# Start-up overlap, full-width normalisation in the feed-forward blocks, final scaling straight from PSUM, and staged DMA placement of the dilated-group values

A Trainium2 kernel in Tile, reviewed for correctness before it was run.

## The reference

~~~python
import math
import jax, jax.numpy as jnp
from jax import lax
import numpy as np
D_MODEL = 1024
BATCH = 1
SEQ = 512
DEPTH = 2
HEAD_DIM = 64
N_HEADS_TOTAL = D_MODEL // HEAD_DIM
N_SB_HEADS = N_HEADS_TOTAL // 4
DIL_GROUPS = ((128, 1), (512, 4), (2048, 16))
N_DIL_GROUPS = len(DIL_GROUPS)
HEADS_PER_GROUP = (N_HEADS_TOTAL - N_SB_HEADS) // N_DIL_GROUPS
N_DIL_HEADS = HEADS_PER_GROUP * N_DIL_GROUPS
D_DIL = N_DIL_HEADS * HEAD_DIM
D_DIL_OUT = HEADS_PER_GROUP * HEAD_DIM
D_SB = N_SB_HEADS * HEAD_DIM
D_IN = 3 * D_DIL + 3 * D_SB + 2 * D_MODEL
D_FF = 128 * ((8 * D_MODEL // 3 + 127) // 128)
ROPE_THETA = 500000.0
ROPE_DIM = HEAD_DIM // 4
Q_BLOCK = 128
RMS_EPS = 1e-6
kernel_name = "hybrid_dilated_stickbreaking_macaron"
def rms_norm(x, gain):
    xf = x.astype(jnp.float32)
    xf = xf * lax.rsqrt(jnp.mean(xf * xf, axis=-1, keepdims=True) + RMS_EPS)
    return (xf * gain.astype(jnp.float32)).astype(x.dtype)
def swiglu(x, w_gate, w_up, w_down):
    return (jax.nn.silu(x @ w_gate) * (x @ w_up)) @ w_down
def rope_tables(seq_len):
    pos = jnp.arange(seq_len, dtype=jnp.float32)
    inv_freq = ROPE_THETA ** (-jnp.arange(0, ROPE_DIM, 2, dtype=jnp.float32) / ROPE_DIM)
    ang = pos[:, None] * inv_freq[None, :]
    return jnp.cos(ang), jnp.sin(ang)
def apply_partial_rope(x, cos, sin):
    half = ROPE_DIM // 2
    x1 = x[..., :half]
    x2 = x[..., half:ROPE_DIM]
    c = cos.astype(x.dtype)
    s = sin.astype(x.dtype)
    return jnp.concatenate([x1 * c - x2 * s, x2 * c + x1 * s, x[..., ROPE_DIM:]], axis=-1)
def dilated_window_attention(q, k, v, window, dilation):
    B, H, T, dh = q.shape
    span = window // dilation
    unit = span * dilation
    t_pad = -(-T // unit) * unit
    n_sub = t_pad // dilation
    n_blk = n_sub // span
    def to_blocks(a):
        a = jnp.pad(a, ((0, 0), (0, 0), (0, t_pad - T), (0, 0)))
        a = a.reshape(B, H, n_sub, dilation, dh).transpose(0, 1, 3, 2, 4)
        return a.reshape(B, H, dilation, n_blk, span, dh)
    qb, kb, vb = to_blocks(q), to_blocks(k), to_blocks(v)
    def with_prev(a):
        prev = jnp.pad(a, ((0, 0), (0, 0), (0, 0), (1, 0), (0, 0), (0, 0)))[:, :, :, :-1]
        return jnp.concatenate([prev, a], axis=4)
    kw, vw = with_prev(kb), with_prev(vb)
    s = jnp.einsum('bhrnqd,bhrnkd->bhrnqk', qb, kw).astype(jnp.float32) * (dh ** -0.5)
    qi = jnp.arange(span)[:, None]
    kj = jnp.arange(2 * span)[None, :]
    dist = qi + span - kj
    band = (dist >= 0) & (dist <= span)
    blk = jnp.arange(n_blk)[:, None, None]
    valid = band[None] & ((blk > 0) | (kj >= span)[None])
    s = jnp.where(valid, s, -jnp.inf)
    m = jnp.max(s, axis=-1, keepdims=True)
    p = jnp.exp(s - m)
    denom = jnp.sum(p, axis=-1, keepdims=True)
    o = jnp.einsum('bhrnqk,bhrnkd->bhrnqd', p, vw.astype(jnp.float32)) / denom
    lse = (m + jnp.log(denom))[..., 0]
    o = o.reshape(B, H, dilation, n_sub, dh).transpose(0, 1, 3, 2, 4).reshape(B, H, t_pad, dh)[:, :, :T]
    lse = lse.reshape(B, H, dilation, n_sub).transpose(0, 1, 3, 2).reshape(B, H, t_pad)[:, :, :T]
    return o, lse
def stick_breaking_attention(q, k, v):
    B, H, T, dh = q.shape
    n_blk = T // Q_BLOCK
    qb = q.reshape(B, H, n_blk, Q_BLOCK, dh).transpose(2, 0, 1, 3, 4)
    kpos = jnp.arange(T)
    vf = v.astype(jnp.float32)
    def block(args):
        q_blk, b = args
        z = jnp.einsum('bhqd,bhkd->bhqk', q_blk, k).astype(jnp.float32) * (dh ** -0.5)
        qpos = b * Q_BLOCK + jnp.arange(Q_BLOCK)
        past = kpos[None, :] < qpos[:, None]
        log_beta = jax.nn.log_sigmoid(z)
        log_keep = jnp.where(past, jax.nn.log_sigmoid(-z), 0.0)
        after = lax.cumsum(log_keep, axis=3, reverse=True) - log_keep
        w = jnp.where(past, jnp.exp(log_beta + after), 0.0)
        return jnp.einsum('bhqk,bhkd->bhqd', w, vf)
    o = lax.map(block, (qb, jnp.arange(n_blk)))
    return o.transpose(1, 2, 0, 3, 4).reshape(B, H, T, dh).astype(q.dtype)
def hybrid_mixer(h, w_in, w_proj_dil, w_proj_sb, w_out, cos, sin):
    B, T, _ = h.shape
    proj = h @ w_in
    o1 = 3 * D_DIL
    o2 = o1 + 3 * D_SB
    o3 = o2 + D_MODEL
    qkv_d = proj[..., :o1].reshape(B, T, 3, N_DIL_HEADS, HEAD_DIM).transpose(2, 0, 3, 1, 4)
    q_d = apply_partial_rope(qkv_d[0], cos, sin)
    k_d = apply_partial_rope(qkv_d[1], cos, sin)
    v_d = qkv_d[2]
    outs, lses = [], []
    for g, (window, dilation) in enumerate(DIL_GROUPS):
        hs = slice(g * HEADS_PER_GROUP, (g + 1) * HEADS_PER_GROUP)
        o, lse = dilated_window_attention(q_d[:, hs], k_d[:, hs], v_d[:, hs], window, dilation)
        outs.append(o)
        lses.append(lse)
    w_grp = jax.nn.softmax(jnp.stack(lses, axis=0), axis=0)
    o_dil = jnp.sum(w_grp[..., None] * jnp.stack(outs, axis=0), axis=0).astype(h.dtype)
    o_dil = o_dil.transpose(0, 2, 1, 3).reshape(B, T, D_DIL_OUT)
    qkv_s = proj[..., o1:o2].reshape(B, T, 3, N_SB_HEADS, HEAD_DIM).transpose(2, 0, 3, 1, 4)
    o_sb = stick_breaking_attention(qkv_s[0], qkv_s[1], qkv_s[2])
    o_sb = o_sb.transpose(0, 2, 1, 3).reshape(B, T, D_SB)
    gate_dil = jax.nn.sigmoid(proj[..., o2:o3])
    gate_sb = jax.nn.sigmoid(proj[..., o3:])
    y = gate_dil * (o_dil @ w_proj_dil) + gate_sb * (o_sb @ w_proj_sb)
    return y @ w_out
def setup_inputs(seed: int = 0) -> dict:
    key = jax.random.key(seed)
    ks = jax.random.split(key, 16)
    f32 = jnp.float32
    def dense(k, shape, fan_in):
        return jax.random.normal(k, shape, f32) * (fan_in ** -0.5)
    def gain(k, shape):
        return 1.0 + 0.05 * jax.random.normal(k, shape, f32)
    return {
        "x": jax.random.normal(ks[0], (BATCH, SEQ, D_MODEL), f32),
        "norm_ffn1": gain(ks[1], (DEPTH, D_MODEL)),
        "ffn1_w_gate": dense(ks[2], (DEPTH, D_MODEL, D_FF), D_MODEL),
        "ffn1_w_up": dense(ks[3], (DEPTH, D_MODEL, D_FF), D_MODEL),
        "ffn1_w_down": dense(ks[4], (DEPTH, D_FF, D_MODEL), D_FF),
        "norm_mix": gain(ks[5], (DEPTH, D_MODEL)),
        "w_in": dense(ks[6], (DEPTH, D_MODEL, D_IN), D_MODEL),
        "w_proj_dil": dense(ks[7], (DEPTH, D_DIL_OUT, D_MODEL), D_DIL_OUT),
        "w_proj_sb": dense(ks[8], (DEPTH, D_SB, D_MODEL), D_SB),
        "w_out": dense(ks[9], (DEPTH, D_MODEL, D_MODEL), D_MODEL),
        "norm_ffn2": gain(ks[10], (DEPTH, D_MODEL)),
        "ffn2_w_gate": dense(ks[11], (DEPTH, D_MODEL, D_FF), D_MODEL),
        "ffn2_w_up": dense(ks[12], (DEPTH, D_MODEL, D_FF), D_MODEL),
        "ffn2_w_down": dense(ks[13], (DEPTH, D_FF, D_MODEL), D_FF),
        "norm_final": gain(ks[14], (D_MODEL,)),
    }
def reference(x, norm_ffn1, ffn1_w_gate, ffn1_w_up, ffn1_w_down, norm_mix, w_in,
              w_proj_dil, w_proj_sb, w_out, norm_ffn2, ffn2_w_gate, ffn2_w_up,
              ffn2_w_down, norm_final):
    T = x.shape[1]
    cos, sin = rope_tables(T)
    for l in range(DEPTH):
        x = x + 0.5 * swiglu(rms_norm(x, norm_ffn1[l]), ffn1_w_gate[l], ffn1_w_up[l], ffn1_w_down[l])
        x = x + hybrid_mixer(rms_norm(x, norm_mix[l]), w_in[l], w_proj_dil[l], w_proj_sb[l],
                             w_out[l], cos, sin)
        x = x + 0.5 * swiglu(rms_norm(x, norm_ffn2[l]), ffn2_w_gate[l], ffn2_w_up[l], ffn2_w_down[l])
    return rms_norm(x, norm_final)
_drawn_inputs = setup_inputs
def setup_inputs(seed=0):
    import zlib
    import numpy as np
    out = dict(_drawn_inputs(seed))
    spreads = {}
    factors = {}
    for name, (base, spread) in spreads.items():
        noise = np.random.default_rng([zlib.crc32(name.encode()), seed]).standard_normal(out[name].shape)
        drawn = base * np.exp(spread * noise) if base else spread * noise
        out[name] = __import__('jax').numpy.asarray(drawn.astype(out[name].dtype))
    for name, factor in factors.items():
        out[name] = (out[name] * factor).astype(out[name].dtype)
    return out
~~~

## The kernel before

This version passed the check below.

~~~python
import math
from contextlib import ExitStack
import concourse.bass as bass
import concourse.tile as tile
from concourse import mybir
from concourse.masks import make_identity
from concourse._compat import with_exitstack
F32 = mybir.dt.float32
F32R = mybir.dt.float32r
AF = mybir.ActivationFunctionType
ALU = mybir.AluOpType
PSUM = bass.MemoryType.PSUM
P = 128
D = 1024
T = 512
KD = D // P
FF = 128 * ((8 * D // 3 + 127) // 128)
NF = FF // P
NT = T // P
HD = 64
EPS = 1e-6
NEG = -3.0e38
SBNEG = -1.0e30
SC = HD ** -0.5
SIGM, SQRT, LNEXP = "sigmoid_and_others", "sqrt_and_others", "natural_log_exp_and_others"
CB = 8
QB = 4
TAIL = 2
HELD = KD
HT = T // 2
GATES = {(0, 0): (), (0, 1): (0, 1), (0, 2): (), (0, 3): (), (1, 0): (2, 3), (1, 1): (), (1, 2): (), (1, 3): (4, 5, 6, 7)}
OTAGS = {"os0": ("os0h", "os0l"), "os1": ("os1h", "os1l"), "od0": ("vs_0", "vs_1"), "od1": ("vs_2", "vs_3")}
class Weights:
    AHEAD = 2
    def __init__(self, nc, raw, split, hold, w):
        self.nc, self.raw, self.split, self.hold, self.w = nc, raw, split, hold, w
        self.nq = w.shape[0] * (CB // QB)
        self.pos = 0
        self.ready = {}
        self.done = 0
        self.chunk = None
    def fill(self, q):
        nc = self.nc
        while self.done <= q and self.done < self.nq:
            c, part = divmod(self.done, CB // QB)
            if part == 0:
                self.chunk = self.raw.tile([P, CB * P], F32, name="wraw", tag="wraw")
                step = P if c == 0 else CB * P
                for o in range(0, CB * P, step * QB):
                    e = min(o + step * QB, CB * P)
                    nc.sync.dma_start(self.chunk[:, o:e], self.w[c, :, o:e])
            src = self.chunk[:, part * QB * P:(part + 1) * QB * P]
            i = self.done - (self.nq - HELD)
            if i < 0:
                hi = self.split.tile([P, QB * P], F32R, name="whi", tag="whi")
                lo = self.split.tile([P, QB * P], F32R, name="wlo", tag="wlo")
            else:
                hi = self.hold.tile([P, QB * P], F32R, name="whi", tag=f"xh{i}")
                lo = self.hold.tile([P, QB * P], F32R, name="wlo", tag=f"xl{i}")
            nc.scalar.copy(hi, src)
            nc.vector.tensor_sub(lo, src, hi.bitcast(F32))
            self.ready[self.done] = (hi, lo)
            self.done += 1
    def quarter(self):
        q = self.pos // QB
        self.fill(q + self.AHEAD)
        self.pos += QB
        return self.ready.pop(q)
    def block(self):
        q, i = divmod(self.pos, QB)
        self.fill(q + self.AHEAD)
        hi, lo = self.ready[q]
        if i == QB - 1:
            self.ready.pop(q)
        self.pos += 1
        return hi[:, i * P:(i + 1) * P], lo[:, i * P:(i + 1) * P]
def nat_to_perm(ap):
    return ap.rearrange("p (r j m) -> p j r m", r=4, j=NT, m=32)
def nat_view(ap):
    return ap.rearrange("p (j r m) -> p j r m", j=NT, r=4, m=32)
@with_exitstack
def trunk(ctx, tc, xin, win, gains, rope, masks, out, depth):
    nc = tc.nc
    def pool(stack, name, bufs=1, **kw):
        return stack.enter_context(tc.tile_pool(name=name, bufs=bufs, reuse_waits="tile", **kw))
    const = pool(ctx, "const")
    xpool = pool(ctx, "xpool")
    hpool = pool(ctx, "hpool")
    rawp = pool(ctx, "rawp", 2)
    splitp = pool(ctx, "splitp", 4)
    npool = pool(ctx, "npool")
    dram = pool(ctx, "dram", KD, space=bass.MemoryType.DRAM)
    psum = pool(ctx, "psum", 2, space=PSUM)
    def bank(tag):
        return psum.tile([P, 512], F32, name="ps_" + tag, tag=tag)
    nc.scalar.preload_act_table_set(SIGM)
    gain = const.tile([P, gains.shape[1]], F32, name="gain")
    nc.sync.dma_start(gain, gains)
    weights = Weights(nc, rawp, splitp, hpool, win)
    xs = []
    for k in range(KD):
        t = xpool.tile([P, T], F32, name=f"x{k}", tag=f"x{k}")
        nc.sync.dma_start(t, xin[k])
        xs.append(t)
        if k == 0:
            weights.fill(0)
    ident = const.tile([P, P], F32, name="ident")
    make_identity(nc, ident)
    ones = const.tile([P, 1], F32, name="ones")
    nc.vector.memset(ones, 1.0)
    def mm3(ps, w, v, start, stop):
        nc.tensor.matmul(ps, w[0], v[0], start=start, stop=False, skip_group_check=True)
        nc.tensor.matmul(ps, w[0], v[1], start=False, stop=False, skip_group_check=True)
        nc.tensor.matmul(ps, w[1], v[0], start=False, stop=stop, skip_group_check=True)
    def project(ps, acts):
        n = len(acts)
        for i, v in enumerate(acts):
            mm3(ps, weights.block(), v, i == 0, i == n - 1)
    def load_table(after, name):
        if name is None:
            return after
        with tc.issue_after(after.ins):
            return nc.scalar.preload_act_table_set(name)
    class Norm:
        def __init__(self, g, table=None):
            self.g = g * KD
            self.table = table
            last = table is None
            self.last = last
            self.h = [None] * KD
            self.rb = None
            self.acc = None
            self.rest = []
        def feed(self, k):
            self.scale(k)
            self.square(k)
        def scale(self, k):
            x = xs[k]
            gk = gain[:, self.g + k:self.g + k + 1]
            if not self.last:
                hi = hpool.tile([P, T], F32R, name=f"xh{k}", tag=f"xh{k}")
                lo = hpool.tile([P, T], F32R, name=f"xl{k}", tag=f"xl{k}")
                nc.scalar.activation(hi, x, AF.Copy, bias=0.0, scale=gk)
                nc.vector.scalar_tensor_tensor(lo, x, gk, hi.bitcast(F32), ALU.mult, ALU.subtract)
                self.h[k] = (hi, lo)
        def square(self, k, c=slice(0, T)):
            x = xs[k][:, c]
            if self.acc is None:
                self.acc = npool.tile([P, T], F32, name="acc", tag="acc")
                nc.scalar.activation(self.acc, x, AF.Square, bias=0.0, scale=1.0)
            else:
                sq = npool.tile([P, T], F32, name="sq", tag="sq")
                nc.scalar.activation(sq[:, c], x, AF.Square, bias=0.0, scale=1.0)
                if k < KD - 1 or not self.last:
                    nc.vector.tensor_add(self.acc[:, c], self.acc[:, c], sq[:, c])
                else:
                    self.rest = [sq]
            if self.last:
                nc.scalar.activation(x, x, AF.Copy, bias=0.0, scale=gain[:, self.g + k:self.g + k + 1])
        def finish(self, j0=0, j1=NT):
            n = j1 - j0
            ps = bank("s")
            for i, sq in enumerate([self.acc] + self.rest):
                for j in range(n):
                    nc.tensor.matmul(ps[:, j:j + 1], sq[:, (j0 + j) * P:(j0 + j + 1) * P], ones[:, 0:1],
                                     start=i + j == 0, stop=i == len(self.rest), skip_group_check=True)
            ms, rt, r0, a = [npool.tile([P, NT], F32, name=t, tag=t)[:, :n] for t in ("ms", "rt", "r0", "ra")]
            nc.vector.tensor_scalar(ms, ps[:, 0:n], 1.0 / D, EPS, ALU.mult, ALU.add)
            sq = nc.scalar.activation(a, ms, AF.Sqrt, bias=0.0, scale=1.0)
            load_table(sq, self.table)
            nc.vector.reciprocal(r0, a)
            nc.vector.tensor_mul(a, r0, r0)
            nc.vector.scalar_tensor_tensor(a, a, -0.5, ms, ALU.mult, ALU.mult)
            nc.vector.scalar_tensor_tensor(rt, a, 1.5, r0, ALU.add, ALU.mult)
            pb = bank("s")
            for j in range(n):
                nc.tensor.matmul(pb[:, j * P:(j + 1) * P], rt[:, j:j + 1].to_broadcast([P, P]), ident,
                                 start=True, stop=True, skip_group_check=True)
            rb = npool.tile([P, T], F32, name="rb", tag="rb", bufs=2)
            nc.scalar.copy(rb[:, :n * P], pb[:, :n * P])
            self.rt, self.rb = rt, rb
    def ffn(norm, nxt, first):
        with ExitStack() as st:
            fp = pool(st, "ffn")
            wk = pool(st, "ffnw", 2)
            hs = []
            for f in range(NF):
                pg, pu = [bank(b) for b in ("mt", "mt", "oo")[f % 3]]
                project(pg, norm.h)
                project(pu, norm.h)
                if f == 0:
                    if first:
                        for k in range(KD):
                            norm.square(k)
                    norm.finish()
                g = wk.tile([P, T], F32, name="fg", tag="fg")
                s = wk.tile([P, T], F32, name="fs", tag="fs")
                nc.vector.tensor_mul(g, pg, norm.rb)
                sig = nc.scalar.activation(s, g, AF.Sigmoid, bias=0.0, scale=1.0)
                nc.gpsimd.tensor_mul(g, g, s)
                nc.gpsimd.tensor_mul(g, g, norm.rb)
                nc.vector.tensor_mul(s, g, pu)
                hi = fp.tile([P, T], F32R, name=f"fh{f}", tag=f"fh{f}")
                lo = fp.tile([P, T], F32R, name=f"fl{f}", tag=f"fl{f}")
                nc.scalar.copy(hi, s)
                nc.vector.tensor_sub(lo, s, hi.bitcast(F32))
                hs.append((hi, lo))
            load_table(sig, SQRT)
            for d in range(KD - TAIL if nxt.last else KD):
                ps = bank("o")
                project(ps, hs)
                nc.vector.scalar_tensor_tensor(xs[d], ps, 0.5, xs[d], ALU.mult, ALU.add)
                nxt.feed(d)
            if nxt.last:
                finale(st, hs, nxt)
    def finale(st, hs, nxt):
        op = pool(st, "fin", 4)
        blocks = [[weights.block() for _ in hs] for _ in range(TAIL)]
        for c0 in range(0, T, HT):
            c = slice(c0, c0 + HT)
            for i, row in enumerate(blocks):
                d = KD - TAIL + i
                ps = bank("o")
                for f, (w, h) in enumerate(zip(row, hs)):
                    mm3(ps[:, :HT], w, [t[:, c] for t in h], f == 0, f == NF - 1)
                nc.vector.scalar_tensor_tensor(xs[d][:, c], ps[:, :HT], 0.5, xs[d][:, c], ALU.mult, ALU.add)
                nxt.square(d, c)
            nxt.finish(c0 // P, (c0 + HT) // P)
            for k in range(0, KD, 2):
                o = op.tile([P, 2, HT], F32, name="o", tag="o")
                eng = nc.gpsimd if k == 2 else nc.vector
                for i in range(2):
                    eng.tensor_mul(o[:, i], xs[k + i][:, c], nxt.rb[:, :HT])
                nc.sync.dma_start(out[k:k + 2, :, c].rearrange("k p t -> p k t"), o)
    def mixer(norm, nxt):
        outer = ExitStack()
        mp = pool(outer, "mix")
        st = ExitStack()
        vp = pool(st, "mixv")
        qp = pool(st, "mixq", 8)
        zp = pool(st, "mixz")
        wk = pool(st, "mixw", 2)
        pp = pool(st, "mixp", 10)
        tp = pool(st, "mixt", 2)
        sp = pool(st, "mixs", 2)
        h = norm.h
        def work(name):
            if name == "of":
                return npool.tile([P, T], F32, name=name, tag="sq")
            return wk.tile([P, T], F32, name=name, tag=name, bufs=1 if name == "qb" else 2)
        klo = []
        for i in range(2):
            row = []
            for e in range(2):
                t = zp.tile([P, T], F32R, name="kl", tag=f"kl{i}{e}")
                nc.gpsimd.memset(t[64 - 64 * e:128 - 64 * e].bitcast(F32), 0.0)
                row.append(t)
            klo.append(row)
        pairs = [0]
        spill = []
        for k in range(KD):
            t = dram.tile([P, T], F32, name="spill", tag="spill")
            nc.sync.dma_start(t, xs[k])
            spill.append(t)
        cr = mp.tile([P, T], F32, name="cr", tag="cr")
        sr = mp.tile([P, T], F32, name="sr", tag="sr")
        nc.scalar.dma_start(cr, rope[0])
        nc.scalar.dma_start(sr, rope[1])
        v0, vs = [], []
        v12 = vp.tile([P, 4, 8, 2, HD], F32R, name="v12", tag="v12")
        def split_v(dst, src, sc):
            v = src.rearrange("p (h d) -> p h d", d=HD)
            nc.scalar.activation(dst[:, :, 0, :], v, AF.Copy, bias=0.0, scale=sc)
            nc.vector.scalar_tensor_tensor(dst[:, :, 1, :], v, sc, dst[:, :, 0, :].bitcast(F32),
                                           ALU.mult, ALU.subtract)
        def project_v(half):
            pv = [bank(b) for b in ("ttoo", "mmtt")[half]]
            for k in range(KD):
                wh, wl = weights.quarter()
                for j in range(NT):
                    c = slice(j * P, (j + 1) * P)
                    a, b = h[k][0][:, c], h[k][1][:, c]
                    nc.tensor.matmul(pv[j], a, wh, start=k == 0, stop=False)
                    nc.tensor.matmul(pv[j], a, wl, start=False, stop=False)
                    nc.tensor.matmul(pv[j], b, wh, start=False, stop=k == KD - 1)
            for j in range(NT):
                if half == 0:
                    sc = norm.rt[:, j:j + 1]
                    for lst, nm, off, pl in ((v0, "v0", 0, vp), (vs, "vs", 256, mp)):
                        t = pl.tile([P, 4, 2, HD], F32R, name=f"{nm}_{j}", tag=f"{nm}_{j}")
                        split_v(t, pv[j][:, off:off + 256], sc)
                        lst.append(t)
                else:
                    for r in range(4):
                        src = slice(32 * r, 32 * r + 32)
                        split_v(v12[32 * j:32 * j + 32, r], pv[j][src], norm.rt[src, j:j + 1])
        def to_t(ap):
            return ap.rearrange("p (j m r) -> p j r m", j=NT, m=32, r=4)
        def same(ap):
            return nat_view(ap)
        def qk_pair(kind, view_q, view_k):
            res = []
            for which in ("q", "k"):
                ps = bank("m")
                project(ps, h)
                if norm.rb is None:
                    norm.finish()
                    nc.gpsimd.tensor_mul(cr, cr, norm.rb)
                    nc.gpsimd.tensor_mul(sr, sr, norm.rb)
                a = work("qa")
                if kind == "rope":
                    b = work("qb")
                    nc.vector.tensor_mul(a, ps, cr)
                    nc.vector.stream_shuffle(b, ps, ROT)
                    nc.gpsimd.tensor_mul(b, b, sr)
                    nc.gpsimd.tensor_add(a, a, b)
                else:
                    nc.vector.scalar_tensor_tensor(a, ps, SC if which == "q" else 1.0, norm.rb,
                                                   ALU.mult, ALU.mult)
                if which == "k":
                    kls = klo[pairs[0] % 2]
                    pairs[0] += 1
                for e in range(2):
                    own = slice(64 * e, 64 * e + 64)
                    oth = slice(64 - 64 * e, 128 - 64 * e)
                    src = nat_view(a[own])
                    hi = qp.tile([P, T], F32R, name=which + "h", tag="q")
                    if which == "q":
                        nc.scalar.copy(view_q(hi[own]), src)
                        nc.vector.tensor_sub(view_q(hi[oth]), src, view_q(hi[own]).bitcast(F32))
                        res.append([hi])
                    else:
                        nc.scalar.copy(view_k(hi[own]), src)
                        nc.sync.dma_start(hi[oth].bitcast(F32), hi[own].bitcast(F32))
                        nc.vector.tensor_sub(view_k(kls[e][own]), src, view_k(hi[own]).bitcast(F32))
                        res[e] += [hi, kls[e]]
            return res
        def scores(ps, qkv, qc, kc, start, stop=True):
            q, kh, kl = qkv
            nc.tensor.matmul(ps, q[:, qc], kh[:, kc], start=start, stop=False, skip_group_check=True)
            nc.tensor.matmul(ps, q[:, qc], kl[:, kc], start=False, stop=stop, skip_group_check=True)
        def tile_c(i, n=1):
            return slice(i * P, (i + n) * P)
        def split_t(ps, w):
            hi = tp.tile([P, T], F32R, name="pth", tag="pth")
            lo = tp.tile([P, T], F32R, name="ptl", tag="ptl")
            nc.scalar.copy(hi[:, :w], ps[:, :w])
            nc.vector.tensor_sub(lo[:, :w], ps[:, :w], hi[:, :w].bitcast(F32))
            return hi, lo
        def gather_o(po, of, e):
            own = slice(64 * e, 64 * e + 64)
            nc.scalar.copy(of[own], po[64:128])
            nc.vector.tensor_add(of[own], po[0:64], of[own])
        def split_o(of, nm):
            tags = OTAGS[nm]
            hi = mp.tile([P, T], F32R, name=nm + "h", tag=tags[0])
            lo = mp.tile([P, T], F32R, name=nm + "l", tag=tags[1])
            nc.scalar.copy(hi, of)
            nc.vector.tensor_sub(lo, of, hi.bitcast(F32))
            return hi, lo
        def stick_scores(qk):
            half = pp.tile([P, T], F32, name="sw", tag="pp")
            heads = []
            for e in range(2):
                full = [pp.tile([P, T], F32, name="sw", tag="pp") for _ in range(2)]
                ws = []
                for j in range(NT):
                    w = (j + 1) * P
                    z = bank("s")
                    scores(z[:, :w], qk[e], tile_c(j), slice(0, w), True, False)
                    nc.tensor.matmul(z[:, j * P:w], identr, msbr, start=False, stop=True, skip_group_check=True)
                    a = (full[0][:, 0:P], half[:, 256 * e:256 * e + 256], full[0][:, P:T], full[1][:, :])[j]
                    c = wk.tile([P, T], F32, name="sc", tag="sc", bufs=2)
                    cv, zv = c[:, :w], z[:, :w]
                    nc.scalar.activation(a, zv, AF.Abs, bias=0.0, scale=1.0)
                    nc.scalar.activation(a, a, AF.Exp, bias=0.0, scale=-1.0)
                    nc.scalar.activation(a, a, AF.Ln, bias=1.0, scale=1.0)
                    nc.vector.scalar_tensor_tensor(a, zv, 0.0, a, ALU.max, ALU.add)
                    nc.vector.tensor_tensor_scan(cv[:, ::-1], a[:, ::-1], ones[:, 0:1].to_broadcast([P, w]), 0.0,
                                                 ALU.add, ALU.mult)
                    nc.vector.tensor_sub(cv, zv, cv)
                    nc.scalar.activation(a.rearrange("p (j r m) -> p j m r", r=4, m=32),
                                         cv.rearrange("p (j m r) -> p j m r", r=4, m=32),
                                         AF.Exp, bias=0.0, scale=1.0)
                    ws.append(a)
                heads.append(ws)
            return heads
        def stick_values(p, heads):
            of = work("of")
            for e, ws in enumerate(heads):
                hd = 2 * p + e
                po = bank("o")
                for i in range(NT):
                    n = NT - i
                    pt = bank("t")
                    for j in range(i, NT):
                        nc.tensor.transpose(pt[:, tile_c(j - i)], ws[j][:, tile_c(i)], ident)
                    hi, lo = split_t(pt, n * P)
                    v = vs[i][:, hd].rearrange("p a d -> p (a d)")
                    for pr in (hi, lo):
                        nc.tensor.matmul(po[:, tile_c(i, n)], v, pr[:, :n * P], start=i == 0 and pr is hi,
                                         stop=False, skip_group_check=True)
                gather_o(po, of, e)
            return split_o(of, f"os{p}")
        def gate(d, b):
            ps = bank("m")
            project(ps, h)
            i = 2 * (d - 2) + b
            if 0 <= i < KD:
                g = xpool.tile([P, T], F32, name="gate", tag=f"x{i}")
            else:
                g = mp.tile([P, T], F32, name="gate", tag="gate", bufs=8)
            nc.vector.tensor_mul(g, ps, norm.rb)
            return g
        gates = {}
        def fill(s, g):
            for d in GATES[s, g]:
                gates[d] = (gate(d, 0), gate(d, 1))
        def dil_scores(s, qk0, st_a, st_b, pn, pm):
            fill(s, 0)
            for e in range(2):
                for i in range(2):
                    ps = bank("s")
                    for u in range(2):
                        j = 2 * i + u
                        c0 = 256 * u + (0 if j else P)
                        c1 = 256 * u + 256
                        scores(ps[:, c0:c1], qk0[e], tile_c(j), slice(max(j - 1, 0) * P, (j + 1) * P), u == 0)
                    for u in range(2):
                        j = 2 * i + u
                        lo_c = 0 if j else P
                        t = pn[e][j]
                        nc.vector.tensor_tensor_reduce(
                            t[:, lo_c:256], ps[:, 256 * u + lo_c:256 * u + 256], mnat[:, lo_c:256],
                            1.0, NEG, ALU.add, ALU.max, st_a[:, 0, e, j:j + 1])
            qk1 = qk_pair("rope", nat_to_perm, nat_to_perm)
            fill(s, 1)
            qk2 = qk_pair("rope", nat_to_perm, nat_to_perm)
            fill(s, 2)
            for e in range(2):
                for i in range(2):
                    ps = bank("s")
                    for u in range(2):
                        r = 2 * i + u
                        scores(ps[:, 256 * u:256 * u + P], qk1[e], tile_c(r), tile_c(r), u == 0)
                        scores(ps[:, 256 * u + P:256 * u + 256], qk2[e], tile_c(r), tile_c(r), False)
                    for u in range(2):
                        r = 2 * i + u
                        nc.vector.tensor_tensor_reduce(
                            pm[e][r], ps[:, 256 * u:256 * u + 256], mperm,
                            1.0, NEG, ALU.add, ALU.max, st_b[:, 0, e, r:r + 1])
        def dil_softmax(st_a, st_b, pn, pm):
            neg = sp.tile([P, 2, 2, NT], F32, name="neg", tag="neg")
            nc.vector.tensor_scalar(neg[:, 0], st_a[:, 0], -SC, None, ALU.mult)
            nc.vector.tensor_scalar(neg[:, 1], st_b[:, 0], -SC, None, ALU.mult)
            for e in range(2):
                for j in range(NT):
                    lo_c = 0 if j else P
                    nc.scalar.activation(pn[e][j][:, lo_c:256], pn[e][j][:, lo_c:256], AF.Exp,
                                         bias=neg[:, 0, e, j:j + 1], scale=SC,
                                         accum_out=st_a[:, 1, e, j:j + 1])
                for r in range(NT):
                    nc.scalar.activation(pm[e][r], pm[e][r], AF.Exp, bias=neg[:, 1, e, r:r + 1],
                                         scale=SC, accum_out=st_b[:, 1, e, r:r + 1])
            bn = sp.tile([P, 2, 2, NT], F32, name="bn", tag="bn")
            for j in range(NT):
                for r in range(4):
                    nc.gpsimd.tensor_copy(bn[32 * r:32 * r + 32, :, :, j], st_b[32 * j:32 * j + 32, :, :, r])
            mx = sp.tile([P, 2, NT], F32, name="mx", tag="mx")
            ea = sp.tile([P, 2, 2, NT], F32, name="ea", tag="ea")
            da = sp.tile([P, 2, NT], F32, name="da", tag="da")
            db = sp.tile([P, 2, NT], F32, name="db", tag="db")
            nc.vector.tensor_max(mx, st_a[:, 0], bn[:, 0])
            nc.vector.tensor_sub(ea[:, 0], st_a[:, 0], mx)
            nc.vector.tensor_sub(ea[:, 1], bn[:, 0], mx)
            last_exp[0] = nc.scalar.activation(ea, ea, AF.Exp, bias=0.0, scale=SC)
            nc.vector.tensor_mul(da, ea[:, 0], st_a[:, 1])
            nc.vector.tensor_mul(db, ea[:, 1], bn[:, 1])
            nc.vector.tensor_add(da, da, db)
            nc.vector.reciprocal(db, da)
            ca = sp.tile([P, 2, NT], F32, name="ca", tag="ca")
            cbn = sp.tile([P, 2, NT], F32, name="cbn", tag="cbn")
            cb = sp.tile([P, 2, NT], F32, name="cb", tag="cb")
            nc.vector.tensor_mul(ca, ea[:, 0], db)
            nc.vector.tensor_mul(cbn, ea[:, 1], db)
            for j in range(NT):
                for r in range(4):
                    nc.gpsimd.tensor_copy(cb[32 * j:32 * j + 32, :, r], cbn[32 * r:32 * r + 32, :, j])
            for e in range(2):
                for j in range(NT):
                    lo_c = 0 if j else P
                    nc.vector.tensor_scalar(pn[e][j][:, lo_c:256], pn[e][j][:, lo_c:256],
                                            ca[:, e, j:j + 1], None, ALU.mult)
                for r in range(NT):
                    nc.vector.tensor_scalar(pm[e][r], pm[e][r], cb[:, e, r:r + 1], None, ALU.mult)
        def dil_values(s, pn, pm):
            of = work("of")
            for e in range(2):
                hd = 2 * s + e
                po = bank("o")
                first = True
                for i in range(2):
                    pt = bank("t")
                    for u in range(2):
                        k = 2 * i + u
                        nc.tensor.transpose(pt[:, 256 * u:256 * u + P], pn[e][k][:, P:256], ident)
                        if k < NT - 1:
                            nc.tensor.transpose(pt[:, 256 * u + P:256 * u + 256], pn[e][k + 1][:, 0:P], ident)
                    hi, lo = split_t(pt, 512 if i == 0 else 384)
                    for u in range(2):
                        k = 2 * i + u
                        n = 2 if k < NT - 1 else 1
                        v = v0[k][:, hd].rearrange("p a d -> p (a d)")
                        for pr in (hi, lo):
                            nc.tensor.matmul(po[:, tile_c(k, n)], v, pr[:, 256 * u:256 * u + n * P], start=first,
                                             stop=False, skip_group_check=True)
                            first = False
                for i in range(2):
                    pt = bank("t")
                    for u in range(2):
                        r = 2 * i + u
                        for g in range(2):
                            nc.tensor.transpose(pt[:, 256 * u + P * g:256 * u + P * g + P],
                                                pm[e][r][:, tile_c(g)], ident)
                    hi, lo = split_t(pt, 512)
                    for u in range(2):
                        r = 2 * i + u
                        dst = nat_view(po)[:, :, r, :]
                        for g in range(2):
                            v = v12[:, r, 4 * g + hd].rearrange("p a d -> p (a d)")
                            for pr in (hi, lo):
                                c = 256 * u + P * g
                                nc.tensor.matmul(dst, v, pr[:, c:c + P].rearrange("p (j m) -> p j m", m=32),
                                                 start=False, stop=False, skip_group_check=True)
                gather_o(po, of, e)
            return split_o(of, f"od{s}")
        def dil_tiles():
            st_a = sp.tile([P, 2, 2, NT], F32, name="sta", tag="sta")
            st_b = sp.tile([P, 2, 2, NT], F32, name="stb", tag="stb")
            tiles = [[pp.tile([P, 2, 256], F32, name="pt", tag="pp") for j in range(NT)] for e in range(2)]
            pn = [[t[:, 0] for t in row] for row in tiles]
            pm = [[t[:, 1] for t in row] for row in tiles]
            return st_a, st_b, pn, pm
        last_exp = [None]
        os_ = []
        sw = []
        for p in range(2):
            sw.append(stick_scores(qk_pair("plain", same, to_t)))
        for half in range(2):
            project_v(half)
        for p in range(2):
            os_.append(stick_values(p, sw[p]))
        od = []
        held = None
        for s in range(2):
            qk0 = qk_pair("rope", same, same)
            if held:
                od.append(dil_values(0, *held))
            tl = dil_tiles()
            dil_scores(s, qk0, *tl)
            dil_softmax(*tl)
            held = tl[2], tl[3]
        od.append(dil_values(1, *held))
        fill(1, 3)
        st.close()
        st = ExitStack()
        yp = pool(st, "mixy")
        wk = pool(st, "mixyw", 2)
        ys = []
        table = load_table(last_exp[0], SIGM)
        def apply_gate(t, o, b):
            with tc.issue_after(table.ins):
                sig = nc.scalar.activation(t, t, AF.Sigmoid, bias=0.0, scale=1.0)
            ps = bank(b)
            project(ps, o)
            nc.vector.tensor_mul(t, t, ps)
            return sig
        for d in sorted(gates):
            apply_gate(gates[d][1], os_, "m")
        for d in range(KD):
            if d not in gates:
                gates[d] = (gate(d, 0), gate(d, 1))
                apply_gate(gates[d][1], os_, "m")
            ga, gb = gates.pop(d)
            sig = apply_gate(ga, od, "t")
            y = wk.tile([P, T], F32, name="y", tag="y")
            nc.gpsimd.tensor_add(y, ga, gb)
            hi = yp.tile([P, T], F32R, name=f"yh{d}", tag=f"yh{d}")
            lo = yp.tile([P, T], F32R, name=f"yl{d}", tag=f"yl{d}")
            nc.scalar.copy(hi, y)
            nc.vector.tensor_sub(lo, y, hi.bitcast(F32))
            ys.append((hi, lo))
            if d >= 2:
                for i in range(2 * d - 4, 2 * d - 2):
                    if i < KD:
                        xs[i] = xpool.tile([P, T], F32, name=f"x{i}", tag=f"x{i}")
                        nc.sync.dma_start(xs[i], spill[i])
        load_table(sig, SQRT)
        for d in range(KD):
            ps = bank("o")
            project(ps, ys)
            nc.vector.tensor_add(xs[d], xs[d], ps)
            nxt.feed(d)
        st.close()
        outer.close()
    norm = Norm(0, SIGM)
    for k in range(KD):
        norm.scale(k)
        if k == 3:
            weights.fill(1)
    mask = const.tile([P, 640], F32, name="mask")
    nc.sync.dma_start(mask, masks)
    mnat, mperm, msb = mask[:, 0:256], mask[:, 256:512], mask[:, 512:640]
    identr = const.tile([P, P], F32R, name="identr")
    msbr = const.tile([P, P], F32R, name="msbr")
    nc.gpsimd.tensor_copy(identr, ident)
    nc.gpsimd.tensor_copy(msbr, msb)
    total = 3 * depth
    for n in range(total):
        nxt = Norm(n + 1, None if n == total - 1 else LNEXP if n % 3 == 0 else SIGM)
        if n % 3 == 1:
            mixer(norm, nxt)
        else:
            ffn(norm, nxt, n == 0)
        norm = nxt
ROT = list(range(8, 16)) + list(range(0, 8)) + list(range(16, 32))
def _tokens():
    import numpy as np
    c = np.arange(T)
    j, r, m = c // 128, (c // 32) % 4, c % 32
    return 128 * j + 4 * m + r
def _rope_tables():
    import numpy as np
    t = _tokens().astype(np.float32)
    half = HD // 8
    inv = (np.float32(500000.0) ** (-np.arange(0, 2 * half, 2, dtype=np.float32) / np.float32(2 * half))).astype(np.float32)
    ang = (t[None, :] * inv[:, None]).astype(np.float32)
    cos, sin = np.cos(ang).astype(np.float32), np.sin(ang).astype(np.float32)
    tab = np.zeros((2, P, T), np.float32)
    tab[0] = 1.0
    for b in (0, HD):
        tab[0, b:b + half] = cos
        tab[0, b + half:b + 2 * half] = cos
        tab[1, b:b + half] = -sin
        tab[1, b + half:b + 2 * half] = sin
    return tab
def _masks():
    import numpy as np
    p = np.arange(P)
    t = 4 * (p % 32) + p // 32
    i = p
    neg = np.float32(NEG)
    z = np.float32(0)
    prev = np.where(t[None, :] >= t[:, None], z, neg)
    own = np.where(t[None, :] <= t[:, None], z, neg)
    low = i[None, :] <= i[:, None]
    g1 = np.where(low, z, neg)
    g2 = np.where(low & ((i[:, None] - i[None, :]) % 4 == 0), z, neg)
    sb = np.where(i[None, :] < t[:, None], z, np.float32(SBNEG))
    return np.ascontiguousarray(np.concatenate([prev, own, g1, g2, sb], 1).astype(np.float32))
def _pack_layer(a, l):
    import numpy as np
    def ffn(g, u, dn):
        g = a[g][l].reshape(KD, P, NF, P).transpose(2, 0, 1, 3)
        u = a[u][l].reshape(KD, P, NF, P).transpose(2, 0, 1, 3)
        gu = np.stack([g, u], 1).reshape(-1, P, P)
        dn = a[dn][l].reshape(NF, P, KD, P).transpose(2, 0, 1, 3).reshape(-1, P, P)
        return [gu, dn]
    w = a["w_in"][l]
    def cols(lo, n):
        return w[:, lo:lo + n].reshape(KD, P, n // P, P)
    def blk(lo, n=P):
        return cols(lo, n).transpose(2, 0, 1, 3).reshape(-1, P, P)
    def kmajor(parts):
        return np.concatenate([cols(lo, n) for lo, n in parts], 2).transpose(0, 2, 1, 3).reshape(-1, P, P)
    dd = 768
    q, k, v = 0, dd, 2 * dd
    qs, ks, vs = 3 * dd, 3 * dd + 256, 3 * dd + 512
    ga, gb = 3 * dd + 768, 3 * dd + 768 + D
    mix = []
    for p in range(2):
        mix += [blk(qs + P * p), blk(ks + P * p)]
    mix += [kmajor([(v, 256), (vs, 256)]), kmajor([(v + 256, 512)])]
    for s in range(2):
        for g in range(4):
            if g < 3:
                mix += [blk(q + 256 * g + P * s), blk(k + 256 * g + P * s)]
            for d in GATES[s, g]:
                mix += [blk(ga + P * d), blk(gb + P * d)]
    pa = a["w_proj_dil"][l].reshape(2, P, KD, P).transpose(2, 0, 1, 3)
    pb = a["w_proj_sb"][l].reshape(2, P, KD, P).transpose(2, 0, 1, 3)
    early = [d for ds in GATES.values() for d in ds]
    mix += [pb[d] for d in sorted(early)]
    for d in range(KD):
        if d not in early:
            mix += [blk(ga + P * d), blk(gb + P * d), pb[d]]
        mix.append(pa[d])
    mix.append(a["w_out"][l].reshape(KD, P, KD, P).transpose(2, 0, 1, 3).reshape(-1, P, P))
    return ffn("ffn1_w_gate", "ffn1_w_up", "ffn1_w_down") + mix + ffn("ffn2_w_gate", "ffn2_w_up", "ffn2_w_down")
def layout(a):
    import numpy as np
    depth = a["w_in"].shape[0]
    tok = _tokens()
    blocks = [b for l in range(depth) for b in _pack_layer(a, l)]
    w = np.concatenate(blocks, 0)
    w = np.ascontiguousarray(w.reshape(-1, CB, P, P).transpose(0, 2, 1, 3)).reshape(-1, P, CB * P)
    x = np.ascontiguousarray(a["x"][0][tok].T.reshape(KD, P, T))
    gs = []
    for l in range(depth):
        gs += [a["norm_ffn1"][l], a["norm_mix"][l], a["norm_ffn2"][l]]
    gs.append(a["norm_final"])
    g = np.ascontiguousarray(np.concatenate([v.reshape(KD, P).T for v in gs], 1))
    return {"x": x, "w": w, "g": g, "rope": _rope_tables(), "masks": _masks()}
def kernel(**inputs):
    import numpy as np
    import concourse.bacc as bacc
    from concourse.bass_utils import run_bass_kernel_spmd
    a = {k: np.asarray(v) for k, v in inputs.items()}
    depth = a["w_in"].shape[0]
    nc = bacc.Bacc("TRN2", target_bir_lowering=False, num_devices=1)
    arrays, aps = {}, []
    for name, v in layout(a).items():
        arrays[f"in_{name}_dram"] = v
        aps.append(nc.dram_tensor(f"in_{name}_dram", v.shape, mybir.dt.from_np(v.dtype), kind="ExternalInput").ap())
    o = nc.dram_tensor("out_0_dram", (KD, P, T), F32, kind="ExternalOutput").ap()
    with tile.TileContext(nc, schedule_with_timeline_sim=True) as tc:
        trunk(tc, *aps, o, depth)
    r = run_bass_kernel_spmd(nc, [arrays], core_ids=[0])
    y = np.asarray(r.results[0]["out_0_dram"]).reshape(D, T)
    res = np.empty((1, T, D), np.float32)
    res[0, _tokens()] = y.T
    return res
~~~

## The change

The change shortens the start of the kernel. The first two weight chunks load interleaved with the input, idle matmuls warm TensorE, and the first gate and up projections run together one k-tile at a time on repacked weights. In the feed-forward blocks the RMS factor comes from two all-ones matmuls that give the sum already broadcast, so the per-token factor needs no second broadcast pass. In the mixer, values for the two permuted groups are scaled and split on all 128 partitions at once and then moved to their permuted place by DMA. The last multiply reads the broadcast factor directly from PSUM on VectorE.

~~~diff
--- before.py
+++ after.py
@@ -27,8 +27,9 @@
 QB = 4
 TAIL = 2
 HELD = KD
 HT = T // 2
+WARM = 8
 GATES = {(0, 0): (), (0, 1): (0, 1), (0, 2): (), (0, 3): (), (1, 0): (2, 3), (1, 1): (), (1, 2): (), (1, 3): (4, 5, 6, 7)}
 OTAGS = {"os0": ("os0h", "os0l"), "os1": ("os1h", "os1l"), "od0": ("vs_0", "vs_1"), "od1": ("vs_2", "vs_3")}
 class Weights:
     AHEAD = 2
@@ -38,27 +39,37 @@
         self.pos = 0
         self.ready = {}
         self.done = 0
         self.chunk = None
+        self.early = []
+    def load(self, eng):
+        c, part = divmod(len(self.early), CB // QB)
+        if part == 0:
+            self.chunk = self.raw.tile([P, CB * P], F32, name="wraw", tag="wraw")
+        o = part * QB * P
+        eng.dma_start(self.chunk[:, o:o + QB * P], self.w[c, :, o:o + QB * P])
+        self.early.append(self.chunk)
     def fill(self, q):
         nc = self.nc
         while self.done <= q and self.done < self.nq:
             c, part = divmod(self.done, CB // QB)
-            if part == 0:
+            if self.done < len(self.early):
+                self.chunk = self.early[self.done]
+            elif part == 0:
                 self.chunk = self.raw.tile([P, CB * P], F32, name="wraw", tag="wraw")
-                step = P if c == 0 else CB * P
-                for o in range(0, CB * P, step * QB):
-                    e = min(o + step * QB, CB * P)
-                    nc.sync.dma_start(self.chunk[:, o:e], self.w[c, :, o:e])
+                nc.sync.dma_start(self.chunk, self.w[c])
             src = self.chunk[:, part * QB * P:(part + 1) * QB * P]
             i = self.done - (self.nq - HELD)
             if i < 0:
                 hi = self.split.tile([P, QB * P], F32R, name="whi", tag="whi")
                 lo = self.split.tile([P, QB * P], F32R, name="wlo", tag="wlo")
             else:
                 hi = self.hold.tile([P, QB * P], F32R, name="whi", tag=f"xh{i}")
                 lo = self.hold.tile([P, QB * P], F32R, name="wlo", tag=f"xl{i}")
-            nc.scalar.copy(hi, src)
+            if self.done:
+                nc.scalar.copy(hi, src)
+            else:
+                nc.vector.tensor_copy(hi, src)
             nc.vector.tensor_sub(lo, src, hi.bitcast(F32))
             self.ready[self.done] = (hi, lo)
             self.done += 1
     def quarter(self):
@@ -92,19 +103,24 @@
     dram = pool(ctx, "dram", KD, space=bass.MemoryType.DRAM)
     psum = pool(ctx, "psum", 2, space=PSUM)
     def bank(tag):
         return psum.tile([P, 512], F32, name="ps_" + tag, tag=tag)
+    weights = Weights(nc, rawp, splitp, hpool, win)
+    gain = const.tile([P, gains.shape[1]], F32, name="gain")
+    warm = hpool.tile([P, T], F32R, name="warm", tag=f"xh{KD - 1}")
+    nc.vector.memset(warm.bitcast(F32), 0.0)
+    nc.scalar.dma_start(gain, gains)
     nc.scalar.preload_act_table_set(SIGM)
-    gain = const.tile([P, gains.shape[1]], F32, name="gain")
-    nc.sync.dma_start(gain, gains)
-    weights = Weights(nc, rawp, splitp, hpool, win)
     xs = []
     for k in range(KD):
         t = xpool.tile([P, T], F32, name=f"x{k}", tag=f"x{k}")
         nc.sync.dma_start(t, xin[k])
         xs.append(t)
-        if k == 0:
-            weights.fill(0)
+        if k % 2 == 0:
+            weights.load(nc.sync)
+    ps = bank("o")
+    for i in range(WARM):
+        nc.tensor.matmul(ps, warm[:, 0:P], warm, start=True, stop=True, skip_group_check=True)
     ident = const.tile([P, P], F32, name="ident")
     make_identity(nc, ident)
     ones = const.tile([P, 1], F32, name="ones")
     nc.vector.memset(ones, 1.0)
@@ -139,9 +155,9 @@
             gk = gain[:, self.g + k:self.g + k + 1]
             if not self.last:
                 hi = hpool.tile([P, T], F32R, name=f"xh{k}", tag=f"xh{k}")
                 lo = hpool.tile([P, T], F32R, name=f"xl{k}", tag=f"xl{k}")
-                nc.scalar.activation(hi, x, AF.Copy, bias=0.0, scale=gk)
+                self.cast = nc.scalar.activation(hi, x, AF.Copy, bias=0.0, scale=gk)
                 nc.vector.scalar_tensor_tensor(lo, x, gk, hi.bitcast(F32), ALU.mult, ALU.subtract)
                 self.h[k] = (hi, lo)
         def square(self, k, c=slice(0, T)):
             x = xs[k][:, c]
@@ -156,8 +172,24 @@
                 else:
                     self.rest = [sq]
             if self.last:
                 nc.scalar.activation(x, x, AF.Copy, bias=0.0, scale=gain[:, self.g + k:self.g + k + 1])
+        def finish_wide(self, pool, onesr):
+            hi, lo = [pool.tile([P, T], F32R, name=n, tag=n) for n in ("sqh", "sql")]
+            nc.scalar.copy(hi, self.acc)
+            nc.vector.tensor_sub(lo, self.acc, hi.bitcast(F32))
+            ps = bank("s")
+            nc.tensor.matmul(ps, onesr, hi, start=True, stop=False, skip_group_check=True)
+            nc.tensor.matmul(ps, onesr, lo, start=False, stop=True, skip_group_check=True)
+            ms, r0, a = [pool.tile([P, T], F32, name=t, tag=t) for t in ("wms", "wr0", "wra")]
+            nc.vector.tensor_scalar(ms, ps, 1.0 / D, EPS, ALU.mult, ALU.add)
+            sq = nc.scalar.activation(a, ms, AF.Sqrt, bias=0.0, scale=1.0)
+            load_table(sq, self.table)
+            nc.vector.reciprocal(r0, a)
+            nc.vector.tensor_mul(a, r0, r0)
+            nc.vector.scalar_tensor_tensor(a, a, -0.5, ms, ALU.mult, ALU.mult)
+            self.rb = npool.tile([P, T], F32, name="rb", tag="rb", bufs=2)
+            nc.vector.scalar_tensor_tensor(self.rb, a, 1.5, r0, ALU.add, ALU.mult)
         def finish(self, j0=0, j1=NT):
             n = j1 - j0
             ps = bank("s")
             for i, sq in enumerate([self.acc] + self.rest):
@@ -177,23 +209,33 @@
                 nc.tensor.matmul(pb[:, j * P:(j + 1) * P], rt[:, j:j + 1].to_broadcast([P, P]), ident,
                                  start=True, stop=True, skip_group_check=True)
             rb = npool.tile([P, T], F32, name="rb", tag="rb", bufs=2)
             nc.scalar.copy(rb[:, :n * P], pb[:, :n * P])
-            self.rt, self.rb = rt, rb
+            self.rt, self.rb, self.pb = rt, rb, pb
     def ffn(norm, nxt, first):
         with ExitStack() as st:
             fp = pool(st, "ffn")
             wk = pool(st, "ffnw", 2)
+            nw = pool(st, "ffnn")
+            onesr = nw.tile([P, P], F32R, name="onesr", tag="onesr")
+            nc.gpsimd.memset(onesr.bitcast(F32), 1.0)
             hs = []
             for f in range(NF):
                 pg, pu = [bank(b) for b in ("mt", "mt", "oo")[f % 3]]
-                project(pg, norm.h)
-                project(pu, norm.h)
-                if f == 0:
-                    if first:
+                if first and f == 0:
+                    for k in range(KD):
+                        if k + 4 < KD:
+                            norm.scale(k + 4)
+                        for ps in (pg, pu):
+                            mm3(ps, weights.block(), norm.h[k], k == 0, k == KD - 1)
+                    with tc.issue_after(norm.cast.ins):
                         for k in range(KD):
                             norm.square(k)
-                    norm.finish()
+                else:
+                    project(pg, norm.h)
+                    project(pu, norm.h)
+                if f == 0:
+                    norm.finish_wide(nw, onesr)
                 g = wk.tile([P, T], F32, name="fg", tag="fg")
                 s = wk.tile([P, T], F32, name="fs", tag="fs")
                 nc.vector.tensor_mul(g, pg, norm.rb)
                 sig = nc.scalar.activation(s, g, AF.Sigmoid, bias=0.0, scale=1.0)
@@ -227,11 +269,11 @@
                 nxt.square(d, c)
             nxt.finish(c0 // P, (c0 + HT) // P)
             for k in range(0, KD, 2):
                 o = op.tile([P, 2, HT], F32, name="o", tag="o")
-                eng = nc.gpsimd if k == 2 else nc.vector
+                eng, r = (nc.gpsimd, nxt.rb) if k == 2 else (nc.vector, nxt.pb)
                 for i in range(2):
-                    eng.tensor_mul(o[:, i], xs[k + i][:, c], nxt.rb[:, :HT])
+                    eng.tensor_mul(o[:, i], xs[k + i][:, c], r[:, :HT])
                 nc.sync.dma_start(out[k:k + 2, :, c].rearrange("k p t -> p k t"), o)
     def mixer(norm, nxt):
         outer = ExitStack()
         mp = pool(outer, "mix")
@@ -290,11 +332,14 @@
                         t = pl.tile([P, 4, 2, HD], F32R, name=f"{nm}_{j}", tag=f"{nm}_{j}")
                         split_v(t, pv[j][:, off:off + 256], sc)
                         lst.append(t)
                 else:
-                    for r in range(4):
-                        src = slice(32 * r, 32 * r + 32)
-                        split_v(v12[32 * j:32 * j + 32, r], pv[j][src], norm.rt[src, j:j + 1])
+                    for g in range(2):
+                        t = pp.tile([P, 4, 2, HD], F32R, name="vn", tag="pp")
+                        split_v(t, pv[j][:, 256 * g:256 * g + 256], norm.rt[:, j:j + 1])
+                        for r in range(4):
+                            nc.gpsimd.dma_start(v12[32 * j:32 * j + 32, r, 4 * g:4 * g + 4].bitcast(F32),
+                                                t[32 * r:32 * r + 32].bitcast(F32))
         def to_t(ap):
             return ap.rearrange("p (j m r) -> p j r m", j=NT, m=32, r=4)
         def same(ap):
             return nat_view(ap)
@@ -603,12 +648,12 @@
             nxt.feed(d)
         st.close()
         outer.close()
     norm = Norm(0, SIGM)
-    for k in range(KD):
+    for k in range(4):
+        if k % 2 == 0:
+            weights.fill(k // 2)
         norm.scale(k)
-        if k == 3:
-            weights.fill(1)
     mask = const.tile([P, 640], F32, name="mask")
     nc.sync.dma_start(mask, masks)
     mnat, mperm, msb = mask[:, 0:256], mask[:, 256:512], mask[:, 512:640]
     identr = const.tile([P, P], F32R, name="identr")
@@ -659,12 +704,14 @@
     sb = np.where(i[None, :] < t[:, None], z, np.float32(SBNEG))
     return np.ascontiguousarray(np.concatenate([prev, own, g1, g2, sb], 1).astype(np.float32))
 def _pack_layer(a, l):
     import numpy as np
-    def ffn(g, u, dn):
+    def ffn(g, u, dn, first=False):
         g = a[g][l].reshape(KD, P, NF, P).transpose(2, 0, 1, 3)
         u = a[u][l].reshape(KD, P, NF, P).transpose(2, 0, 1, 3)
         gu = np.stack([g, u], 1).reshape(-1, P, P)
+        if l == 0 and first:
+            gu[:2 * KD] = gu[:2 * KD].reshape(2, KD, P, P).transpose(1, 0, 2, 3).reshape(-1, P, P).copy()
         dn = a[dn][l].reshape(NF, P, KD, P).transpose(2, 0, 1, 3).reshape(-1, P, P)
         return [gu, dn]
     w = a["w_in"][l]
     def cols(lo, n):
@@ -695,9 +742,9 @@
         if d not in early:
             mix += [blk(ga + P * d), blk(gb + P * d), pb[d]]
         mix.append(pa[d])
     mix.append(a["w_out"][l].reshape(KD, P, KD, P).transpose(2, 0, 1, 3).reshape(-1, P, P))
-    return ffn("ffn1_w_gate", "ffn1_w_up", "ffn1_w_down") + mix + ffn("ffn2_w_gate", "ffn2_w_up", "ffn2_w_down")
+    return ffn("ffn1_w_gate", "ffn1_w_up", "ffn1_w_down", True) + mix + ffn("ffn2_w_gate", "ffn2_w_up", "ffn2_w_down")
 def layout(a):
     import numpy as np
     depth = a["w_in"].shape[0]
     tok = _tokens()
~~~

## The check

The check is the build for the chip, then a run in the instruction-level simulator with its race detector on. The run must end, and the outputs must be finite and agree with the reference within bounds. The ways it can end:

A. it passes
B. a data race: two accesses to the same memory (SBUF, PSUM or DRAM) that nothing orders, a PSUM bank conflict among them
C. a semaphore race: a wait that different increments can meet, or an increment or clear that is not ordered with a wait and can change what the wait sees
D. deadlock or hang: instructions wait on each other for ever, whether the build finds the cycle, the simulator stops, or the run times out
E. NaN or inf turns up in an output or on the way
F. wrong values: finite, but they differ from the reference by more than the check allows
G. a read of memory that was never written or still holds another tile's data, or an access out of bounds
H. the build refuses the kernel: no space, an operand or instruction that the hardware rules do not allow, or a check of the builder such as low-precision accumulation
I. the chip stops the program with an error

## The review, before the run

**Weight stream.** `load` runs at k = 0, 2, 4, 6, which gives four quarters in two `wraw` tiles, equal to the two slots of `rawp`. `fill` takes `self.early[self.done]` for quarters 0 to 3 and allocates again at quarter 4 with part 0. Safe.

**Repacked first blocks.** The host reorders `gu[:2 * KD]` to k-major gate, up. The loop consumes `for ps in (pg, pu)` inside k. These match, and only layer 0's first feed-forward is affected on either side. `norm.scale(k + 4)` writes h[4..7] before their use.

**Warm-up.** `warm` takes tag `xh7` and is fully written by the memset. The later `xh7` tile waits for its matmuls. The unused `o` bank is released after the last warm matmul. Safe.

**finish_wide.** All-ones weights times hi plus lo give column sums on every partition. The Newton step is the one in `finish`. `rt` is not set here, but only the mixer reads `rt`, and the mixer still calls `finish`.

**Space.** The standing pools take about 84 KiB, `fp` 88, `wk` 8, the new pool 10.5 and `fin` 8. The total is about 199 KiB, under the roughly 208 KiB usable that the Trainium skill gives in "SBUF — State Buffer". The mixer pools do not grow.

**Finale.** Each VectorE multiply has one PSUM input. ScalarE's copy of `pb` and VectorE's reads share a bank, but `project_v` already has that pattern in `split_v` on one `pv[j]`. `pb` holds the 256 columns that are read.

**v12 layout.** `v12[32j+m, r, 4g+h]` receives `t[32r+m, h]`, the same mapping as before. Shapes are [32, 4, 2, 64] on both sides.

**Slots of tag "pp": the place that deserves the least trust.** The new staging tile is `t = pp.tile([P, 4, 2, HD], F32R, name="vn", tag="pp")`, and the pool is `pp = pool(st, "mixp", 10)`.

`stick_scores` takes one `half` plus two `full` tiles for each of two heads, so five per pair. Both pairs run before `project_v`, so ten tiles are live and every slot is taken. All ten are last read by `nc.tensor.transpose(pt[...], ws[j][...], ident)` in `stick_values`, which the code places after both `project_v` calls. The first `vn` tile is the eleventh and must wait for a transpose in `stick_values`.

That would be mere waiting if `stick_values` could run ahead, since it needs only `vs` from half 0. But its `pt = bank("t")` needs a PSUM slot of tag `t`, which has two. `project_v(1)` uses `"mmtt"`, so `pv[2]` and `pv[3]` hold both. Their first writes precede `pt`'s in the code, and slots of one tag go in that order.

They are released only when `split_v(t, pv[j][:, 256 * g:256 * g + 256], ...)` has read them for j = 2 and 3. Those are the fifth to eighth `vn` tiles, which cannot get `pp` slots either.

The cycle is:
- `vn` waits for a `pp` slot held by the stick-breaking weights.
- Those weights wait for the transposes into `pt`.
- `pt` waits for a `t` bank held by `pv[2]` or `pv[3]`.
- Those banks wait for `split_v` into `vn`.

Nothing else reads or frees any member. The old code wrote straight into `v12` and needed no `pp` slot, so the `t` banks drained. The dilated tiles that also use `pp` come after `stick_values` and cannot help. The scheduler should find no way forward when the kernel is built.

Chances: A 6%, B 2%, C 1%, D 85%, E 1%, F 1%, G 1%, H 3%, I 0%.

Forecast: D

## The result

The version deadlocked.

~~~text
DeadlockException: Deadlock detected!
Tile vn_3582 (needed by I-3583, InstActivation from kernel.py::315) is waiting for a slot of tag 'pp' of pool 'mixp' (bufs=10); all of that tag's slots are held by sw_2988, sw_2989, sw_2990, sw_3039, sw_3040, sw_3177, sw_3178, sw_3179, sw_3228, sw_3229.
Tile ps_t_3640 (needed by I-3641, InstMatmult from kernel.py::442) is waiting for a slot of tag 't' of pool 'psum' (bufs=2); all of that tag's slots are held by ps_t_3444, ps_t_3445.
Tile ps_m_3812 (needed by I-3819, InstMatmult from kernel.py::128) is waiting for a slot of tag 'm' of pool 'psum' (bufs=2); all of that tag's slots are held by ps_m_3442, ps_m_3443.
Tile whi_3862 (needed by I-3864, InstTensorCopy from kernel.py::69) is waiting for a slot of tag 'whi' (without tag= or offset=, a tile's tag is its name) of pool 'splitp' (bufs=4); all of that tag's slots are held by whi_3550, whi_3566, whi_3815, whi_3831.
Tile wraw_3994 (needed by I-3995, InstDMACopy from kernel.py::59) is waiting for a slot of tag 'wraw' (without tag= or offset=, a tile's tag is its name) of pool 'rawp' (bufs=2); all of that tag's slots are held by wraw_3860, wraw_3947.
If the tiles on a line above must be live at the same time, raise bufs= for their tag or give some of them another tag.
  line 773, in kernel: with tile.TileContext(nc, schedule_with_timeline_sim=True) as tc:
~~~

## The repair

A later version passed the same check. Against the failing version:

~~~diff
--- before.py
+++ after.py
@@ -334,7 +334,7 @@
                         lst.append(t)
                 else:
                     for g in range(2):
-                        t = pp.tile([P, 4, 2, HD], F32R, name="vn", tag="pp")
+                        t = qp.tile([P, 4, 2, HD], F32R, name="vn", tag="q")
                         split_v(t, pv[j][:, 256 * g:256 * g + 256], norm.rt[:, j:j + 1])
                         for r in range(4):
                             nc.gpsimd.dma_start(v12[32 * j:32 * j + 32, r, 4 * g:4 * g + 4].bitcast(F32),
@@ -589,16 +589,18 @@
         last_exp = [None]
         os_ = []
         sw = []
-        for p in range(2):
-            sw.append(stick_scores(qk_pair("plain", same, to_t)))
-        for half in range(2):
-            project_v(half)
+        sw.append(stick_scores(qk_pair("plain", same, to_t)))
+        project_v(0)
+        sw.append(stick_scores(qk_pair("plain", same, to_t)))
+        project_v(1)
+        qk0 = qk_pair("rope", same, same)
         for p in range(2):
             os_.append(stick_values(p, sw[p]))
         od = []
         held = None
         for s in range(2):
-            qk0 = qk_pair("rope", same, same)
+            if s:
+                qk0 = qk_pair("rope", same, same)
             if held:
                 od.append(dil_values(0, *held))
             tl = dil_tiles()
@@ -727,7 +729,7 @@
     mix = []
     for p in range(2):
         mix += [blk(qs + P * p), blk(ks + P * p)]
-    mix += [kmajor([(v, 256), (vs, 256)]), kmajor([(v + 256, 512)])]
+        mix.append(kmajor([(v, 256), (vs, 256)] if p == 0 else [(v + 256, 512)]))
     for s in range(2):
         for g in range(4):
             if g < 3:
~~~

## Which parts matter

Each of these was run through the same check:

- only the part of the repair at lines 337 to 337 (from `t = pp.tile([P, 4, 2, HD], F32R, name="vn", tag="pp")`) of the failing version: passed the check
- only the part of the repair at lines 730 to 730 (from `mix += [kmajor([(v, 256), (vs, 256)]), kmajor([(v + 256, 512)])]`) of the failing version: deadlocked, as before

## Why

**The lines.** The changed half-1 branch of `project_v` stages its values in `t = pp.tile([P, 4, 2, HD], F32R, name="vn", tag="pp")`. The pool is `pp = pool(st, "mixp", 10)`. The old branch wrote `v12` directly and asked for no `pp` slot.

**Code order.** Both `stick_scores` calls come first, then `project_v(0)`, then `project_v(1)`, then both `stick_values` calls.
- Each `stick_scores` call takes one `half` and two `full` tiles for each of two heads, which is five. Two calls take ten, so every `pp` slot is full before `project_v`.
- The last readers of those ten tiles are the transposes `nc.tensor.transpose(pt[:, tile_c(j - i)], ws[j][:, tile_c(i)], ident)` in `stick_values`, later than `project_v(1)`.
- `project_v(1)` takes its banks from `"mmtt"`, so `pv[2]` and `pv[3]` hold both `t` banks. Their last readers are the `split_v` calls for j = 2 and 3, which write the fifth to eighth `vn` tiles.
- The next `t` tile in the code is the `pt` of the first `stick_values` call.

**The cycle in the message.** No `vn` tile is among the holders and tiles of one tag are first written in code order, so `vn_3582` is the first one. It waits for a slot held by ten `sw` tiles. Their release needs the transposes, and these need `ps_t_3640`, which waits for a slot held by `ps_t_3444` or `ps_t_3445`. Those are `pv[2]` and `pv[3]`, freed only by later `vn` writes. Those writes queue behind the first `vn` in the same tag.

**The other lines of the message.** They lie off this cycle. `ps_m_3812` waits for one of the `m` banks of `pv[0]` and `pv[1]`, also freed only by `split_v`. The next `m` request in the code is the first rope projection. The waits for `whi` and `wraw` fit a weight stream backed up behind that projection.

**The repair.** `t = qp.tile([P, 4, 2, HD], F32R, name="vn", tag="q")` alone passed the check, so it is sufficient. A `q` tile and a `vn` tile each hold 512 four-byte values per partition, so the slot size does not change. The two plain `qk_pair` calls fill the eight `q` slots with four `hi` tiles each. Their last readers are the `scores` matmuls of `stick_scores`, which stand before `project_v(1)` and need no `t` bank. The `vn` tiles therefore wait only for earlier work, and their own slots return once the copies to `v12` finish. This removes the cycle and does not merely silence the check.

**The rest of the repair.** The changed packing at line 730 alone deadlocked as before. It is the host-side partner of the new call order, because the weight stream must match the order of use. The reordering of calls was not run alone. As read, it still places both `stick_scores` calls before `project_v(1)` and both `stick_values` calls after, so a `vn` in `pp` would meet the same ten holders. On this reading the reordering alone would not remove this fault.

**Not settled.** Whether raising `bufs` of `mixp` to 11 would also work was not run.

## On a chip

No program reaches a chip: the exception is raised at the line `with tile.TileContext(nc, schedule_with_timeline_sim=True) as tc:`, while slots are being assigned during the build. This rests on the tool message; no run shows what the same circular waits would do on silicon.

## The review in hindsight

The review was right in both letter and cause. The deciding step was the slot count for tag `pp`: "five per pair. Both pairs run before `project_v`, so ten tiles are live and every slot is taken." It then asked where those ten tiles are last read and found the readers later in the code than the new request.

It did not stop at a full pool. It asked whether the later readers could run ahead, and closed that way out with the two `t` banks held by `pv[2]` and `pv[3]`. The message names the same two resources with the same holders. The review did not mention the blocked `m` bank and weight tiles, but these are not needed for the cycle.

## What to carry to other kernels

When a new temporary borrows an existing tag, count the tiles of that tag live at that point and find the last reader of each in code order. If a full tag's holders are read only later, check whether those readers need anything that the waiting code itself holds, PSUM banks included. A tag of the same slot size whose holders are last read earlier in the code is a candidate to check in the same way: here, moving this temporary to such a tag, with no extra buffers, was enough to pass.
